# A change to a kernel

A Trainium2 kernel in raw Bass. Each change is traced through the code before it is run; then its result is given, and at the end why.

## The inputs

From the reference program:

~~~python
D_MODEL = 1024
BATCH = 1
SEQ = 1024
DEPTH = 1
CONV_CH = D_MODEL // 2
CONV_K = 3
N_HEADS = 8
HEAD_DIM = (D_MODEL // 2) // N_HEADS
N_KV_HEADS = 2
GQA = N_HEADS // N_KV_HEADS
N_BRANCH = 3
CMP_BLOCK = 32
CMP_STRIDE = 16
CMP_HIDDEN = 256
SEL_BLOCK = 64
SEL_TOP = 16
WINDOW = 512
Q_BLOCK = 128
D_FF = ((8 * D_MODEL // 3 + 255) // 256) * 256
NORM_EPS = 1e-6
kernel_name = "hymba_conv_nsa_alibi_block"
_drawn_inputs = setup_inputs
def setup_inputs(seed: int = 0) -> dict:
    key = jax.random.key(seed)
    ks = jax.random.split(key, 20)
    nrm = jax.random.normal
    d_in = sum(_proj_sizes())
    f = jnp.float32
    return {
        "x": nrm(ks[0], (BATCH, SEQ, D_MODEL), f),
        "norm1_g": 1.0 + 0.1 * nrm(ks[1], (DEPTH, D_MODEL), f),
        "w_in": nrm(ks[2], (DEPTH, D_MODEL, d_in), f) * D_MODEL ** -0.5,
        "conv_w": nrm(ks[3], (DEPTH, CONV_K, CONV_CH), f) * CONV_K ** -0.5,
        "k_cmp_pos": 0.1 * nrm(ks[4], (DEPTH, CMP_BLOCK, HEAD_DIM), f),
        "k_cmp_w1": nrm(ks[5], (DEPTH, CMP_BLOCK * HEAD_DIM, CMP_HIDDEN), f) * (CMP_BLOCK * HEAD_DIM) ** -0.5,
        "k_cmp_w2": nrm(ks[6], (DEPTH, CMP_HIDDEN, HEAD_DIM), f) * CMP_HIDDEN ** -0.5,
        "v_cmp_pos": 0.1 * nrm(ks[7], (DEPTH, CMP_BLOCK, HEAD_DIM), f),
        "v_cmp_w1": nrm(ks[8], (DEPTH, CMP_BLOCK * HEAD_DIM, CMP_HIDDEN), f) * (CMP_BLOCK * HEAD_DIM) ** -0.5,
        "v_cmp_w2": nrm(ks[9], (DEPTH, CMP_HIDDEN, HEAD_DIM), f) * CMP_HIDDEN ** -0.5,
        "gn_conv_g": 1.0 + 0.1 * nrm(ks[10], (DEPTH, CONV_CH), f),
        "gn_nsa_g": 1.0 + 0.1 * nrm(ks[11], (DEPTH, N_HEADS * HEAD_DIM), f),
        "w_out": nrm(ks[12], (DEPTH, CONV_CH + N_HEADS * HEAD_DIM, D_MODEL), f) * (CONV_CH + N_HEADS * HEAD_DIM) ** -0.5,
        "norm2_g": 1.0 + 0.1 * nrm(ks[13], (DEPTH, D_MODEL), f),
        "w_gate": nrm(ks[14], (DEPTH, D_MODEL, D_FF), f) * D_MODEL ** -0.5,
        "w_up": nrm(ks[15], (DEPTH, D_MODEL, D_FF), f) * D_MODEL ** -0.5,
        "w_down": nrm(ks[16], (DEPTH, D_FF, D_MODEL), f) * D_FF ** -0.5,
        "norm_f_g": 1.0 + 0.1 * nrm(ks[17], (D_MODEL,), f),
    }
def setup_inputs(seed=0):
    import zlib
    import numpy as np
    out = dict(_drawn_inputs(seed))
    spreads = {}
    factors = {'k_cmp_pos': 8.0}
    for name, (base, spread) in spreads.items():
        noise = np.random.default_rng([zlib.crc32(name.encode()), seed]).standard_normal(out[name].shape)
        drawn = base * np.exp(spread * noise) if base else spread * noise
        out[name] = __import__('jax').numpy.asarray(drawn.astype(out[name].dtype))
    for name, factor in factors.items():
        out[name] = (out[name] * factor).astype(out[name].dtype)
    return out
~~~

## The kernel

This version passes the check below. Parts that the changes do not touch are left out, as marked.

~~~python
from contextlib import ExitStack
import concourse.bass as bass
from concourse import mybir
P = 128
SEQ, DM = 1024, 1024
NT = SEQ // P
KD = DM // P
HALVES, HT = 2, NT // 2
HN = HT * P
CONV = 512
CT = CONV // P
NH, HD, NKV, GQA = 8, 64, 2, 4
CMP_BLOCK, CMP_STRIDE, CMP_HID = 32, 16, 256
NC = (SEQ - CMP_BLOCK) // CMP_STRIDE + 1
NB = NKV * NC
LP = CMP_BLOCK // 2
SEL_BLOCK, SEL_TOP = 64, 16
assert SEQ // SEL_BLOCK <= SEL_TOP
WIN_T = 4
WINDOW = WIN_T * P
DFF = 2816
FT = DFF // P
EPS = 1e-6
NBR = 3
NGATE = NH * NBR
D_IN = 3 * CONV + NH * HD + 6 * NKV * HD + NGATE
Q0 = 3 * CONV
KC0, VC0, KS0, VS0, KW0, VW0 = (Q0 + NH * HD + P * n for n in range(6))
QT = NH * HD // P
FIRST_COLS = [Q0 + P * t for t in range(QT)] + [KS0, KW0, VS0, VW0, KC0, VC0]
N_FIRST = len(FIRST_COLS)
N_IN = N_FIRST + 3 * CT + 1
GATE0 = P - NGATE
ACT_EV = N_FIRST + CT + 1
DVE_EV = N_FIRST + 2 * CT
PIECES = [(0, 8), (8, 8), (16, FT - 16)]
NPC = len(PIECES)
CMP_PC = 4
W_CMP = HALVES * N_IN
W_BACK = W_CMP + 2 * CMP_PC
N_OUT = HALVES * KD
N_FFN = 2 * FT + NPC * KD
W_END = W_BACK + N_OUT + HALVES * N_FFN
MASKED = -1.0e38
CMP, SEL, WIN = range(NBR)
FLOOR = -1.0e30
SLOTS = 8
UNITS = NT * NKV
CMP_AT = SEQ + WINDOW + P
KiB = 1024
def key_tiles(i):
    j0 = max(0, i - WIN_T)
    sel = [(0, j, P * j) for j in range(i + 1)]
    win = [(1, j, P * (i + 1) + P * (j - j0)) for j in range(j0, i + 1)]
    return sel + win + [(2, 0, P * (i + 1) + P * (i + 1 - j0))]
KTS = [key_tiles(u // NKV) for u in range(UNITS)]
KT_BASE = [sum(len(k) for k in KTS[:u]) for u in range(UNITS + 1)]
ITEMS = 2 * GQA
N_ITEMS = ITEMS * UNITS
BEATS = ITEMS + 2
N_KT = KT_BASE[UNITS]
GROUP_END = [KT_BASE[u] + max(q for q, (b, _, _) in enumerate(KTS[u]) if b == br)
             for u in range(UNITS) for br in range(NBR)]
GROUP_START = [0] + [e + 1 for e in GROUP_END[:-1]]
def slot_of(n):
    return (n + GQA) % SLOTS
def beat_tiles(u, b):
    n = len(KTS[u])
    return range(KT_BASE[u] + n * b // BEATS, KT_BASE[u] + n * (b + 1) // BEATS)
def unit_of(kt):
    return max(u for u in range(UNITS) if KT_BASE[u] <= kt)
def rows_of(kt):
    u = unit_of(kt)
    return NC if KTS[u][kt - KT_BASE[u]][0] == 2 else P
def groups_ending(kt):
    return [g for g in range(NBR * UNITS) if GROUP_END[g] == kt]
def hymba_block(nc, x, norm1_g, w_in, conv_w, k_cmp_pos, k_cmp_w1, k_cmp_w2, v_cmp_pos, v_cmp_w1,
                v_cmp_w2, gn_conv_g, gn_nsa_g, w_out, norm2_g, w_gate, w_up, w_down, norm_f_g, out):
    f32, f32r = mybir.dt.float32, mybir.dt.float32r
    ALU = mybir.AluOpType
    ACT = mybir.ActivationFunctionType
# ... lines 82 to 95 left out
    with ctx:
        origin = (nc.sbuf_base + 31) // 32 * 32
        limit = nc.sbuf_usable_end
        def at(name, offset, shape, dt=f32):
            size = 4
            for n in shape[1:]:
                size *= n
            assert origin + offset + size <= limit, (name, origin + offset + size - limit)
            return nc.alloc_sbuf_tensor_at(name, shape, dt, offset=origin + int(offset))
        def sem(name):
            return ctx.enter_context(nc.semaphore(name))
        place = [0]
        def small(name, shape, dt=f32):
            size = 4
            for n in shape[1:]:
                size *= n
            t = at(name, place[0], shape, dt)
            place[0] += (size + 31) // 32 * 32
            assert place[0] <= 8 * KiB, place[0]
            return t
# ... lines 116 to 152 left out
        useq = at("useq", 194 * KiB, [P, CT, HN + 2])
        junk1 = at("junk1", 203 * KiB, [P, DM])
        csq = at("csq", 198 * KiB, [P, 2, HN])
        crms = at("crms", 202 * KiB, [P, SEQ])
        ks = at("ks", 128 * KiB, [P, 2, 2, NKV, SEQ], f32r)
        blk = at("blk", 160 * KiB, [P, LP, NB])
        bhi = at("bhi", 168 * KiB, [P, LP, NB], f32r)
        blo = at("blo", 176 * KiB, [P, LP, NB], f32r)
        hid = at("hid", 184 * KiB, [P, 4, CMP_HID])
        hidT = at("hidT", 188 * KiB, [P, 2, NB])
        dsel = at("dsel", 189 * KiB, [P, SEQ])
        dwin = at("dwin", 193 * KiB, [P, WINDOW + P])
        dcmp = at("dcmp", 195.5 * KiB, [P, NT, NC])
        probs = at("probs", 72 * KiB, [P, SLOTS, CMP_AT + HD])
        pthi = at("pthi", 160 * KiB, [P, 2, GQA * P], f32r)
        ptlo = at("ptlo", 164 * KiB, [P, 2, GQA * P], f32r)
        osb = at("osb", 168 * KiB, [P, 2, GQA * P])
        parts = at("parts", 198 * KiB, [P, 2, NBR, GQA * HD])
        nsa = at("nsa", 172 * KiB, [P, NT, NH * HD])
        gnsa = at("gnsa", 204 * KiB, [P, NH * HD])
        junk2 = at("junk2", 126 * KiB, [P, NH * HD])
        mhi = at("mhi", 24 * KiB, [P, HALVES, KD, HN], f32r)
        mlo = at("mlo", 128 * KiB, [P, HALVES, KD, HN], f32r)
        nnsa = [at("nnsa0", 144 * KiB, [P, 2, NH * HD]),
                at("nnsa1", 56 * KiB, [P, 2, NH * HD])]
        junk3 = at("junk3", 60 * KiB, [P, NH * HD])
        res = [at("res0", 188 * KiB, [P, HT, DM]),
               at("res1", 172 * KiB, [P, HT, DM])]
        yT = at("yT", 100 * KiB, [P, 2, HN])
# ... lines 182 to 189 left out
        psum = ctx.enter_context(nc.psum_tensor("psum", [P, 8, 512], f32))
# ... lines 191 to 200 left out
        tr = sem("tr")
# ... lines 202 to 218 left out
        c_done = sem("c_done")
# ... lines 220 to 238 left out
        pt_lo = sem("pt_lo")
        pv = sem("pv")
# ... lines 241 to 245 left out
        gn_in = sem("gn_in")
# ... lines 247 to 249 left out
        s_n = sem("s_n")
# ... lines 251 to 262 left out
        def raw(ap):
            return ap.bitcast(f32)
        def slot(w):
            return w % 2
        def w_of(hf, stage):
            return W_BACK + {"out": KD * hf, "glu": N_OUT + N_FFN * hf, "down": N_OUT + N_FFN * hf + 2 * FT}[stage]
        @block.sync
        def _(sp):
            def load_w(w, par, src, cols=1024):
                sp.wait_ge(w_lo, w - 1)
                sp.dma_start(wraw[:, par, 0:cols].rearrange("p (k m) -> p k m", m=src.shape[2]), src)\
                    .then_inc(w_in_sem[par], 16)
            def cols_of(k):
                if k < N_FIRST:
                    return FIRST_COLS[k]
                if k == N_IN - 1:
                    return D_IN - P
                c, n = divmod(k - N_FIRST, 3)
                return P * c + (CONV, 2 * CONV, 0)[n]
            def store(hf):
                for t in range(HT):
                    sp.wait_ge(fin, HT * hf + t + 1)
                    sp.dma_start(out_t[:, HT * hf + t, :], res[hf][:, t, :]).then_inc(stored, 16)
# ... lines 286 to 323 left out
            for hf in range(HALVES):
                for k in range(N_IN):
# ... lines 326 to 328 left out
                    if (hf, k) in ((0, 18), (0, 19), (1, 1), (1, 2)):
                        t = HT + k - 18 if hf == 0 else HT + 1 + k
                        sp.wait_ge(tr, 2 * (t - 1))
                        sp.dma_start(xin[:, t % 2, :], x_t[:, t, :]).then_inc(x_in[t % 2], 16)
                    if k >= 2:
# ... lines 334 to 337 left out
            for br in range(2):
                for part in range(2):
                    for g in range(NKV):
                        for d in range(2):
                            sp.dma_start(raw(ks[HD * d:HD * (d + 1), br, part, g, :]),
                                         raw(kT[HD * g:HD * (g + 1), br, part, :])).then_inc(ks_out, 16)
            for n in range(2):
                for pc in range(CMP_PC):
                    w = W_CMP + CMP_PC * n + pc
                    load_w(w, slot(w), w1_k[n][:, 4 * pc:4 * pc + 4, :])
            sp.wait_ge(c_done, HALVES * CT)
            sp.dma_start(gnsa[:, :], gn_nsa_g[0].partition_broadcast(P)).then_inc(gn_in, 16)
            def out_tile(m):
                w = W_BACK + m
                c = P * (m % KD)
                load_w(w, slot(w), w_out_k[:, :, c:c + P])
            sp.wait_ge(pt, KT_BASE[UNITS - 1])
            for m in range(2):
                out_tile(m)
            sp.wait_ge(sel_read, UNITS * GQA)
            sp.wait_ge(wc_read, UNITS * GQA)
            sp.dma_start(res[0][:, 0:2, :], x_t[:, 0:2, :]).then_inc(res_in[0], 16)
            for m in range(2, 4):
                out_tile(m)
            sp.wait_ge(o_done, UNITS)
            sp.dma_start(res[0][:, 2:HT, :], x_t[:, 2:HT, :]).then_inc(res_in[0], 16)
            for m in range(4, 6):
                out_tile(m)
            sp.wait_ge(s_n, NT)
            sp.dma_start(res[1][:, :, :], x_t[:, HT:NT, :]).then_inc(res_in[1], 16)
            sp.wait_ge(cm_lo, HALVES * CT)
            sp.dma_start(g2[:, :], norm2_g[0].partition_broadcast(P)).then_inc(g2_in, 16)
            sp.dma_start(gf[:, :], norm_f_g.partition_broadcast(P)).then_inc(g2_in, 16)
            for m in range(6, KD):
                out_tile(m)
            w0 = w_of(1, "out")
            with sp.Fori(0, KD // 2) as mm:
                for d in range(2):
                    load_w(mm * 2 + (w0 + d), slot(w0 + d), w_out_k[:, :, ds(mm * (2 * P) + P * d, P)])
            for hf in range(HALVES):
                w0 = w_of(hf, "glu")
                with sp.Fori(0, FT) as f:
                    for d, src in enumerate((w_gate_k, w_up_k)):
                        load_w(f * 2 + (w0 + d), slot(w0 + d), src[:, :, ds(f * P, P)])
# ... lines 382 to 390 left out
            store(1)
            sp.wait_ge(stored, 16 * NT)
        @block.gpsimd
        def _(pool):
            def w_lo_of(w, par, cols=1024):
                pool.wait_ge(w_hi, w + 1)
                pool.tensor_tensor(wlo[:, par, 0:cols], wraw[:, par, 0:cols], raw(whi[:, par, 0:cols]),
                                   ALU.subtract).then_inc(w_lo, 1)
# ... lines 399 to 430 left out
            pool.affine_select(out=dwin[:, :], in_=dwin[:, :], compare_op=ALU.is_ge, fill=MASKED,
                               base=WINDOW, pattern=[[-1, WINDOW + P]], channel_multiplier=1).then_inc(pool_own, 1)
            pool.affine_select(out=dcmp[:, :, :], in_=dcmp[:, :, :], compare_op=ALU.is_ge, fill=MASKED,
                               base=1 - CMP_BLOCK, pattern=[[P, NT], [-CMP_STRIDE, NC]],
                               channel_multiplier=1).then_inc(consts, 1)
            pool.wait_ge(pool_own, 7)
            pool.affine_select(out=dwin[:, :], in_=dwin[:, :], compare_op=ALU.is_ge, fill=MASKED,
                               base=-1, pattern=[[1, WINDOW + P]], channel_multiplier=-1).then_inc(consts, 1)
            for w in range(W_CMP, W_BACK):
                w_lo_of(w, slot(w))
            def conv_lo(hf, c):
                pool.wait_ge(cm_hi, CT * hf + c + 1)
                pool.tensor_tensor(mlo[:, hf, c, :], convT[:, c, HN * hf:HN * (hf + 1)], raw(mhi[:, hf, c, :]),
                                   ALU.subtract).then_inc(cm_lo, 1)
            for u in range(UNITS):
                if u == UNITS - 1:
                    for c in range(CT):
                        conv_lo(0, c)
                    for w in range(W_BACK, W_BACK + 2):
                        w_lo_of(w, slot(w))
                i, g = divmod(u, NKV)
                o = nsa[:, i, GQA * HD * g:GQA * HD * (g + 1)]
                pool.wait_ge(o_part, NBR * (u + 1))
                pool.tensor_tensor(o, parts[:, u % 2, 2, :], parts[:, u % 2, 0, :], ALU.add).then_inc(pool_own, 1)
                pool.wait_ge(pool_own, 8 + u)
                pool.tensor_tensor(o, o, parts[:, u % 2, 1, :], ALU.add).then_inc(o_done, 1)
            pool.wait_ge(tr, TR_NSA + HT)
            for m in range(2, 2 + CT):
                w_lo_of(W_BACK + m, slot(W_BACK + m))
                conv_lo(1, m - 2)
            with pool.Fori(2 + CT, N_OUT, 2) as k:
                for d in range(2):
                    w_lo_of(k + (W_BACK + d), slot(W_BACK + d))
            for hf in range(HALVES):
                w0 = w_of(hf, "glu")
                with pool.Fori(0, 2 * FT, 2) as k:
                    for d in range(2):
                        w_lo_of(k + (w0 + d), slot(w0 + d))
                w0 = w_of(hf, "down")
                with pool.Fori(0, KD // 2) as mm:
# ... lines 471 to 475 left out
        def _(act):
            def w_hi_of(w, par, pairs, cols=1024):
                act.wait_ge(w_in_sem[par], pairs * 16)
                act.activation(whi[:, par, 0:cols], wraw[:, par, 0:cols], ACT.Copy).then_inc(w_hi, 1)
            def next_w(w, pairs, cols=1024, par=None):
                act.wait_ge(w_used, w - 1)
                w_hi_of(w, slot(w) if par is None else par, pairs, cols)
            def norm_tile(hf, t, n):
                act.wait_ge(x_in[n % 2], 16 * (n // 2 + 1))
                act.activation(junk1[:, :], xin[:, n % 2, :], ACT.Square, accum_out=ssq[:, n:n + 1])\
                    .then_inc(x_sq, 1)
                act.wait_ge(x_ms, 2 * n + 1)
                act.activation(rms[:, n:n + 1], ssq[:, n:n + 1], ACT.Sqrt).then_inc(x_sq, 1)
            def norm_hi(t, n):
                for b in range(2):
                    act.wait_ge(tr, 2 * n + b + 1)
                    act.activation(uhi[:, 4 * b:4 * b + 4, P * t:P * (t + 1)],
                                   psum[:, 2 * (n % 2) + b, :].rearrange("p (k m) -> p k m", m=P),
                                   ACT.Copy).then_inc(tr_hi, 1)
# ... lines 495 to 565 left out
            for n in range(2):
# ... lines 567 to 583 left out
                if n == 0:
                    act.activation(kcc[:, 0, :, 0:NC], psum[:, 3, 0:NB].rearrange("p (g m) -> p g m", g=NKV),
                                   ACT.Copy).then_inc(cc_hi, 1)
                else:
                    act.activation(vcc[0:NC, :, 0:HD],
                                   psum[0:NC, 3, 0:P].rearrange("p (g d) -> p g d", g=NKV),
                                   ACT.Copy).then_inc(cc_hi, 1)
            def exp_item(m):
                n, wc = divmod(m, 2)
                i, s = n // GQA // NKV, slot_of(n)
                n_sel, n_win = P * (i + 1), P * min(i + 1, WIN_T + 1)
                act.wait_ge(wc_read if wc else sel_read, n + 1)
                cols = ((WIN, n_sel, n_win), (CMP, n_sel + n_win, NC)) if wc else ((SEL, 0, n_sel),)
                for br, c0, cn in cols:
                    ins = act.activation(probs[:, s, c0:c0 + cn], probs[:, s, c0:c0 + cn], ACT.Exp, scale=-1.0,
                                         bias=nmax[:, s, br:br + 1], accum_out=rsum[:, s, br:br + 1])
                ins.then_inc(exped, 1)
            def outputs(g):
                act.wait_ge(pv, GROUP_END[g] + 1)
                act.activation(osb[:, g % 2, :], psum[:, 6 + g % 2, :], ACT.Copy).then_inc(o_sb, 1)
            def hi_tile(kt):
                rows = rows_of(kt)
                act.wait_ge(pt, kt + 1)
                if kt >= 2:
                    act.wait_ge(pv, kt - 1)
                act.activation(pthi[0:rows, kt % 2, :], psum[0:rows, 4 + kt % 2, :], ACT.Copy)\
                    .then_inc(pt_hi, 1)
                for g in groups_ending(kt - 1):
                    outputs(g)
            def square(k, src, col, junk):
                if k:
                    act.wait_ge(s_sq, k)
                act.activation(junk, src, ACT.Square, accum_out=ssq[:, col:col + 1]).then_inc(s_sq, 1)
            def root(ms, c0, c1):
                act.wait_ge(s_ms, ms)
                act.activation(rms[:, c0:c1], ssq[:, c0:c1], ACT.Sqrt).then_inc(s_sq, 1)
            def conv_hi(hf, c):
                act.activation(mhi[:, hf, c, :], convT[:, c, HN * hf:HN * (hf + 1)], ACT.Copy).then_inc(cm_hi, 1)
            def nsa_hi(t):
                act.wait_ge(tr, TR_NSA + t + 1)
                c = P * (t % HT)
                act.activation(mhi[:, t // HT, CT:KD, c:c + P], psum[:, t % 2, :].rearrange("p (k m) -> p k m", m=P),
                               ACT.Copy).then_inc(tr_hi, 1)
            def beside_last(b):
                if b == 0:
                    root(1, 0, NT - 1)
                    act.wait_ge(qk_wc, UNITS * GQA)
                if 1 <= b <= CT:
                    conv_hi(0, b - 1)
                if 3 <= b < 3 + HT:
                    nsa_hi(b - 3)
                if b in (7, 8):
                    w = W_BACK + b - 7
                    next_w(w, w // 2 + 1)
# ... lines 638 to 642 left out
                        hi_tile(kt)
                    if b < ITEMS and u + 1 < UNITS:
                        exp_item(ITEMS * (u + 1) + b)
                    if u == UNITS - 1:
                        beside_last(b)
                if u >= NKV and u % NKV == 0:
                    i = u // NKV - 1
                    act.wait_ge(o_done, u)
                    square(i, nsa[:, i, :], i, junk2[:, :])
            for g in groups_ending(N_KT - 1):
                outputs(g)
            def copy_y(n, par, bank):
                act.wait_ge(y_tr, n - 1)
                act.activation(yT[:, par, :], psum[:, bank, :], ACT.Copy).then_inc(y_sb, 1)
            def h_square(k, src, t):
                square(sq_base(k) + t, src[:, t, :], HT * (k % 2) + t, nrm[:, 1, :])
            def h_root(k):
                c0 = HT * (k % 2)
                root(ms_base(k) + 1, c0, c0 + HT)
            def h_hi(hf, t):
                for b in range(2):
                    act.wait_ge(tr, tr_h(hf) + 2 * t + b + 1)
                    act.activation(vhi[:, 4 * b:4 * b + 4, P * t:P * (t + 1)],
                                   psum[:, 2 * (t % 2) + b, :].rearrange("p (k m) -> p k m", m=P),
                                   ACT.Copy).then_inc(tr_hi, 1)
            for n in range(N_OUT):
                w = W_BACK + n
# ... lines 670 to 674 left out
                else:
                    act.activation(yT[:, n, :], psum[:, 4 + n, :], ACT.Copy).then_inc(y_sb, 1)
                if n == 0:
                    act.wait_ge(o_done, UNITS)
# ... lines 679 to 695 left out
            for hf in range(HALVES):
                w0, f0 = w_of(hf, "glu"), FT * hf
                def silu_of(f, par):
                    act.activation(silu[:, par, :], psum[:, 2 * par, :], ACT.Silu).then_inc(sil, 1)
                def glu_step(f, par, first):
                    a = w0 + 1
                    act.wait_ge(w_used, f * 2 + (a - 1))
                    w_hi_of(f * 2 + a, slot(a), f + (a // 2 + 1))
                    if not first:
                        silu_of(f - 1, 1 - par)
                    b = w0 + 2
                    act.wait_ge(w_used, f * 2 + (b - 1))
                    w_hi_of(f * 2 + b, slot(b), f + (b // 2 + 1))
                    if not first:
                        act.wait_ge(glu, f + f0)
                        act.activation(hhi[:, ds(f - 1, 1), :],
                                       silu[:, 1 - par:2 - par, :], ACT.Copy).then_inc(g_hi, 1)
                glu_step(0, 0, True)
                if hf:
                    act.wait_ge(y_add, N_OUT + KD)
                    for t in range(HT):
                        h_square(2, res[0], t)
                glu_step(1, 1, False)
                if hf:
                    h_root(2)
                with act.Fori(2, FT, 2) as f:
                    for d in range(2):
                        act.wait_ge(g_lo, f + (f0 + d - 2))
                        glu_step(f + d, d, False)
                act.wait_ge(w_used, w0 + 2 * FT)
                act.wait_ge(g_lo, f0 + FT - 2)
                silu_of(FT - 1, 1)
                act.wait_ge(glu, f0 + FT)
                act.activation(hhi[:, FT - 1, :], silu[:, 1, :], ACT.Copy).then_inc(g_hi, 1)
                w0, y0 = w_of(hf, "down"), N_OUT + KD * hf
                act.wait_ge(g_lo, f0 + FT)
# ... lines 732 to 762 left out
        def _(pe):
            def mm3(bank_ap, w_ap_hi, w_ap_lo, x_hi, x_lo, first, last):
                pe.matmul(bank_ap, w_ap_hi, x_hi, start=first, stop=False)
                pe.matmul(bank_ap, w_ap_hi, x_lo, start=False, stop=False)
                return pe.matmul(bank_ap, w_ap_lo, x_hi, start=False, stop=last)
            def dense(par, bank, xh, xl, k0=0, nk=KD, first=True, last=True):
                for k in range(nk):
                    c = slice(P * k, P * (k + 1))
                    ins = mm3(psum[:, bank, :], whi[:, par, c], wlo[:, par, c], xh[:, k0 + k, :], xl[:, k0 + k, :],
                              first and k == 0, last and k == nk - 1)
                return ins
# ... lines 774 to 874 left out
            def scores(m):
                n, wc = divmod(m, 2)
                u, j = divmod(n, GQA)
                i, g = divmod(u, NKV)
                q = qs[:, GQA * g + j, P * i:P * (i + 1)]
                n_sel, n_win = P * (i + 1), P * min(i + 1, WIN_T + 1)
                def against(br, bank, start_key, keys):
                    for c in range(0, keys, 512):
                        cn = min(512, keys - c)
                        o = psum[:, bank + c // 512, 0:cn]
                        for part in range(2):
                            ins = pe.matmul(o, q, ks[:, br, part, g, start_key + c:start_key + c + cn],
                                            start=part == 0, stop=part == 1)
                    return ins
                if n:
                    pe.wait_ge(wc_read if wc else sel_read, n)
                if wc:
                    against(1, 2, n_sel - n_win, n_win)
                    for part in range(2):
                        ins = pe.matmul(psum[:, 3, P:P + NC + 1], q, kcc[:, part, g, :],
                                        start=part == 0, stop=part == 1)
                    ins.then_inc(qk_wc, 1)
                else:
                    against(0, 0, 0, n_sel).then_inc(qk_sel, 1)
            def transposes(kt):
                u = unit_of(kt)
                col, rows = KTS[u][kt - KT_BASE[u]][2], rows_of(kt)
                if kt == KT_BASE[u]:
                    pe.wait_ge(exped, ITEMS * (u + 1))
                if kt >= 2:
                    pe.wait_ge(pt_lo, kt - 1)
                for j in range(GQA):
                    s = slot_of(GQA * u + j)
                    ins = pe.transpose(psum[0:rows, 4 + kt % 2, P * j:P * (j + 1)], probs[:, s, col:col + rows],
                                       ident[:, :])
                ins.then_inc(pt, 1)
            def values(kt):
                u = unit_of(kt)
                br, t, _ = KTS[u][kt - KT_BASE[u]]
                g, rows, group = u % NKV, rows_of(kt), NBR * u + br
                v = vcc[0:rows, g, :] if br == 2 else vs[:, br, t, g, :]
                pe.wait_ge(pt_lo, kt + 1)
                first, last = kt == GROUP_START[group], kt == GROUP_END[group]
                if first and group >= 2:
                    pe.wait_ge(o_part, group - 1)
                o = psum[:, 6 + group % 2, :]
                pe.matmul(o, v, pthi[0:rows, kt % 2, :], start=first, stop=False)
                pe.matmul(o, v, ptlo[0:rows, kt % 2, :], start=False, stop=last).then_inc(pv, 1)
                for e in groups_ending(kt - 1):
                    folded(e)
            def folded(g):
                pe.wait_ge(o_sb, g + 1)
                for j in range(GQA):
                    ins = pe.matmul(psum[:, 6 + g % 2, HD * j:HD * (j + 1)], osb[:, g % 2, P * j:P * (j + 1)],
                                    fold[:, :], start=True, stop=True)
                ins.then_inc(o_tok, 1)
            pe.wait_ge(consts, CONSTS_ALL)
# ... lines 932 to 939 left out
            def nsa_turn(t):
                pe.wait_ge(s_n, t + 1)
                pe.wait_ge(tr_lo, TR_NSA + t - 1)
                for k in range(CT):
                    ins = pe.transpose(psum[:, t % 2, P * k:P * (k + 1)],
                                       nnsa[t // HT][:, t % 2, P * k:P * (k + 1)], ident[:, :])
                ins.then_inc(tr, 1)
            for u in range(UNITS):
                for b in range(BEATS):
                    m = ITEMS * (u + 1) + b + 1
                    if b < ITEMS and m < N_ITEMS:
                        scores(m)
                    for kt in beat_tiles(u, b):
                        transposes(kt)
                        if kt:
                            values(kt - 1)
                    if u == UNITS - 1 and 2 <= b < 2 + HT:
                        nsa_turn(b - 2)
            values(N_KT - 1)
            def turn(n, par):
                pe.wait_ge(y_sb, n + 1)
                for t in range(HT):
                    ins = pe.transpose(psum[:, 6 + par, P * t:P * (t + 1)], yT[:, par, P * t:P * (t + 1)],
                                       ident[:, :])
                ins.then_inc(y_tr, 1)
            def project(n, par, hf):
                pe.wait_ge(w_lo, n + (W_BACK + 1))
                dense(slot(W_BACK + par), 4 + par, mhi[:, hf], mlo[:, hf]).then_inc(w_used, 1)
            def h_turn(hf, t):
                pe.wait_ge(s_n, NT + HT * hf + t + 1)
                for b in range(2):
                    n = tr_h(hf) + 2 * t + b
                    pe.wait_ge(tr_lo, n - 3 if t >= 2 else tr_h(hf))
                    for k in range(4):
                        ins = pe.transpose(psum[:, 2 * (t % 2) + b, P * k:P * (k + 1)],
                                           nrm[:, t % 2, P * (4 * b + k):P * (4 * b + k + 1)], ident[:, :])
                    ins.then_inc(tr, 1)
            pe.wait_ge(tr_lo, TR_NSA + HT)
            pe.wait_ge(tr_hi, TR_NSA + HT)
            pe.wait_ge(cm_lo, CT)
            project(0, 0, 0)
# ... lines 981 to 996 left out
            def out_step(n, par):
                pe.wait_ge(y_sb, n - 1)
                project(n, par, 1)
                pe.wait_ge(y_add, n - 3)
                turn(n - 2, par)
# ... lines 1002 to 1028 left out
                def down(m, e):
                    pe.wait_ge(y_sb, m + (y0 + e - 1))
                    for n, (k0, nk) in enumerate(PIECES):
                        d = NPC * e + n
                        pe.wait_ge(w_lo, m * NPC + (w0 + d + 1))
                        dense(slot(w0 + d), 4 + e, hhi, hlo, k0, nk, n == 0, n == NPC - 1).then_inc(w_used, 1)
                def down_step(m, e):
                    down(m, e)
                    pe.wait_ge(y_add, m + (y0 + e - 3))
                    turn(m + (y0 + e - 2), e)
# ... lines 1039 to 1052 left out
        def _(dve):
            class Own:
                n = 0
            def did(ins):
                ins.then_inc(own, 1)
                Own.n += 1
            def settle():
                dve.wait_ge(own, Own.n)
# ... lines 1061 to 1065 left out
                def norm_tile(t):
                    n = HT * hf + t
                    dve.wait_ge(x_sq, 2 * n + 1)
                    dve.tensor_scalar(ssq[:, n:n + 1], ssq[:, n:n + 1], 1.0 / DM, EPS, ALU.mult, ALU.add)\
                        .then_inc(x_ms, 1)
                    dve.wait_ge(x_sq, 2 * n + 2)
                    dve.reciprocal(inv[:, n:n + 1], rms[:, n:n + 1]).then_inc(x_ms, 1)
                    dve.wait_ge(x_ms, 2 * n + 2)
                    if n == 0:
                        dve.wait_ge(vecs, 16)
                    dve.scalar_tensor_tensor(xin[:, n % 2, :], xin[:, n % 2, :], inv[:, n:n + 1], g1b[:, :],
                                             ALU.mult, ALU.mult).then_inc(x_n, 1)
                def norm_lo(t):
                    n = HT * hf + t
                    for b in range(2):
                        dve.wait_ge(tr_hi, 2 * n + b + 1)
                        sl = (slice(None), slice(4 * b, 4 * b + 4), slice(P * t, P * (t + 1)))
                        dve.tensor_tensor(ulo[sl], psum[:, 2 * (n % 2) + b, :].rearrange("p (k m) -> p k m", m=P),
                                          raw(uhi[sl]), ALU.subtract).then_inc(tr_lo, 1)
# ... lines 1085 to 1146 left out
            def norm_conv():
                for hf in range(HALVES):
                    cr = crms[:, HN * hf:HN * (hf + 1)]
                    dve.wait_ge(c_rt, hf + 1)
                    did(dve.reciprocal(cr, cr))
                    settle()
                    for c in range(CT):
                        ct = convT[:, c, HN * hf:HN * (hf + 1)]
                        dve.scalar_tensor_tensor(ct, ct, gconv[:, c:c + 1], cr, ALU.mult, ALU.mult)\
                            .then_inc(c_done, 1)
# ... lines 1157 to 1209 left out
                def one(br, col, cols, src, dist):
                    return dve.tensor_tensor_reduce(
                        out=probs[:, s, col:col + cols], in0=src, in1=dist, scale=-slope, scalar=-FLOOR,
                        op0=ALU.add, op1=ALU.min, accum_out=nmax[:, s, br:br + 1])
# ... lines 1214 to 1222 left out
            def weigh(u):
                i, g = divmod(u, NKV)
                s = slice(slot_of(GQA * u), slot_of(GQA * u) + GQA)
                dve.wait_ge(exped, ITEMS * (u + 1))
                did(dve.tensor_scalar(rsafe[:, s, :], rsum[:, s, :], 1e-30, None, ALU.max))
                settle()
                did(dve.reciprocal(rinv[:, s, :], rsafe[:, s, :]))
                settle()
                did(dve.tensor_tensor(wgt[:, s, :], rinv[:, s, :],
                                      gates[:, i, NBR * GQA * g:NBR * GQA * (g + 1)]
                                      .rearrange("p (h b) -> p h b", b=NBR), ALU.mult))
                settle()
            def weighed(gr):
                u, br = divmod(gr, NBR)
                s0 = slot_of(GQA * u)
                w = wgt[:, s0:s0 + GQA, (SEL, WIN, CMP)[br]].unsqueeze(2).broadcast_to([P, GQA, HD])
                dve.wait_ge(o_tok, gr + 1)
                if u >= 2:
                    dve.wait_ge(o_done, u - 1)
                dve.tensor_tensor(parts[:, u % 2, br, :].rearrange("p (h d) -> p h d", d=HD),
                                  psum[:, 6 + gr % 2, 0:GQA * HD].rearrange("p (h d) -> p h d", d=HD), w,
                                  ALU.mult).then_inc(o_part, 1)
            def lo_tile(kt):
                rows = rows_of(kt)
                dve.wait_ge(pt_hi, kt + 1)
                dve.tensor_tensor(ptlo[0:rows, kt % 2, :], psum[0:rows, 4 + kt % 2, :],
                                  raw(pthi[0:rows, kt % 2, :]), ALU.subtract).then_inc(pt_lo, 1)
                for gr in groups_ending(kt - 2):
                    weighed(gr)
            def mean(c0, c1, width, squares):
                dve.wait_ge(s_sq, squares)
                dve.tensor_scalar(ssq[:, c0:c1], ssq[:, c0:c1], 1.0 / width, EPS, ALU.mult, ALU.add)\
                    .then_inc(s_ms, 1)
            def inverse(steps, c0, c1, roots):
                dve.wait_ge(s_sq, roots)
                dve.reciprocal(inv[:, c0:c1], rms[:, c0:c1]).then_inc(s_ms, 1)
                dve.wait_ge(s_ms, steps)
            def nsa_norm(t):
                if t % HT >= 2:
                    dve.wait_ge(tr, TR_NSA + t - 1)
                dve.scalar_tensor_tensor(nnsa[t // HT][:, t % 2, :], nsa[:, t, :], inv[:, t:t + 1], gnsa[:, :],
                                         ALU.mult, ALU.mult).then_inc(s_n, 1)
            def nsa_lo(t):
                dve.wait_ge(tr_hi, TR_NSA + t + 1)
                c = P * (t % HT)
                dve.tensor_tensor(mlo[:, t // HT, CT:KD, c:c + P],
                                  psum[:, t % 2, :].rearrange("p (k m) -> p k m", m=P),
                                  raw(mhi[:, t // HT, CT:KD, c:c + P]), ALU.subtract).then_inc(tr_lo, 1)
            def beside_last(b):
                if b == 0:
                    inverse(2, 0, NT - 1, NT)
                    dve.wait_ge(gn_in, 16)
                    dve.wait_ge(qk_wc, UNITS * GQA)
                if 1 <= b < 1 + HT:
                    nsa_norm(b - 1)
                if 3 <= b < 3 + HT:
                    nsa_lo(b - 3)
# ... lines 1280 to 1285 left out
                for b in range(BEATS):
                    if b < ITEMS and u + 1 < UNITS:
                        masked(ITEMS * (u + 1) + b)
                    if b == 0:
                        weigh(u)
                    for kt in beat_tiles(u, b):
                        lo_tile(kt)
                    if u == UNITS - 1:
                        beside_last(b)
            for kt in range(N_KT - 2, N_KT):
                for gr in groups_ending(kt):
                    weighed(gr)
            def h_mean(k):
                c0 = HT * (k % 2)
                mean(c0, c0 + HT, DM, sq_base(k) + HT)
            def h_inverse(k):
                c0 = HT * (k % 2)
                inverse(ms_base(k) + 2, c0, c0 + HT, sq_base(k) + HT + 1)
            def h_norm(hf, t):
                if t >= 2:
                    dve.wait_ge(tr, tr_h(hf) + 2 * (t - 1))
                c = HT * hf + t
                dve.scalar_tensor_tensor(nrm[:, t % 2, :], res[hf][:, t, :], inv[:, c:c + 1], g2[:, :],
                                         ALU.mult, ALU.mult).then_inc(s_n, 1)
            def h_lo(hf, t):
                for b in range(2):
                    dve.wait_ge(tr_hi, tr_h(hf) + 2 * t + b + 1)
                    sl = (slice(None), slice(4 * b, 4 * b + 4), slice(P * t, P * (t + 1)))
                    dve.tensor_tensor(vlo[sl], psum[:, 2 * (t % 2) + b, :].rearrange("p (k m) -> p k m", m=P),
                                      raw(vhi[sl]), ALU.subtract).then_inc(tr_lo, 1)
            def add_y(n, par, dst):
                dve.wait_ge(y_tr, n + 1)
                dve.tensor_tensor(dst, dst, psum[:, 6 + par, :].rearrange("p (t m) -> p t m", t=HT), ALU.add)\
                    .then_inc(y_add, 1)
            def add_col(n):
                c = P * (n % KD)
                hf = n // KD % HALVES
                add_y(n, n % 2, res[hf][:, :, c:c + P])
            def final(hf, t):
                c = HT * hf + t
                dve.scalar_tensor_tensor(res[hf][:, t, :], res[hf][:, t, :], inv[:, c:c + 1], gf[:, :],
                                         ALU.mult, ALU.mult).then_inc(fin, 1)
# ... lines 1328 to 1357 left out
                def glu_of(f, par):
                    dve.wait_ge(sil, f + (f0 + 1))
                    dve.wait_ge(w_used, f * 2 + (w0 + 2))
                    dve.tensor_tensor(silu[:, par, :], silu[:, par, :], psum[:, 2 * par + 1, :], ALU.mult)\
                        .then_inc(glu, 1)
                    dve.wait_ge(g_hi, f + (f0 + 1))
                    dve.tensor_tensor(hlo[:, ds(f, 1), :], silu[:, par:par + 1, :], raw(hhi[:, ds(f, 1), :]),
                                      ALU.subtract).then_inc(g_lo, 1)
# ... lines 1366 to 1397 left out
CONSTS_FIRST = 2 + CT + 2
CONSTS_ALL = CONSTS_FIRST + 3
VECS = 16 * (1 + 1 + 3 + 2 * 3)
TR_NSA = 2 * NT
def sq_base(k):
    return NT + 2 + (HT + 1) * k
def ms_base(k):
    return 4 + 2 * k
def tr_h(hf):
    return TR_NSA + NT + 2 * HT * hf
_INS = ["x", "norm1_g", "w_in", "conv_w", "k_cmp_pos", "k_cmp_w1", "k_cmp_w2", "v_cmp_pos", "v_cmp_w1",
        "v_cmp_w2", "gn_conv_g", "gn_nsa_g", "w_out", "norm2_g", "w_gate", "w_up", "w_down", "norm_f_g"]
def kernel(**inputs):
# ... lines 1411 to 1415 left out
    for name in _INS:
        a = np.ascontiguousarray(inputs[name])
        arrays[f"in_{name}"] = a
        args.append(nc.dram_tensor(f"in_{name}", a.shape, mybir.dt.from_np(a.dtype), kind="ExternalInput").ap())
    args.append(nc.dram_tensor("out_h", (1, SEQ, DM), mybir.dt.float32, kind="ExternalOutput").ap())
# ... lines 1421 to 1424 left out
~~~

## The check

Each version is built for the chip and then run in the instruction-level simulator with its race detector on. The run must end, and the outputs must be finite and agree with the reference within bounds. A version can fail by a data race, a semaphore race, a deadlock, NaN or inf, wrong values, a read of memory that it has not written, or a refusal by the build. The simulator fills memory that was never written with NaN and refuses most reads of bytes that still belong to an earlier tile.

## Change 1, to the kernel above

~~~diff
--- before.py
+++ after.py
@@ -57,8 +57,9 @@
 KT_BASE = [sum(len(k) for k in KTS[:u]) for u in range(UNITS + 1)]
 ITEMS = 2 * GQA
 N_ITEMS = ITEMS * UNITS
-BEATS = ITEMS + 2
+BEATS = ITEMS + 1
 N_KT = KT_BASE[UNITS]
+LAG = 2
 GROUP_END = [KT_BASE[u] + max(q for q, (b, _, _) in enumerate(KTS[u]) if b == br)
              for u in range(UNITS) for br in range(NBR)]
 GROUP_START = [0] + [e + 1 for e in GROUP_END[:-1]]
@@ -159,17 +160,17 @@
         bhi = at("bhi", 168 * KiB, [P, LP, NB], f32r)
         blo = at("blo", 176 * KiB, [P, LP, NB], f32r)
         hid = at("hid", 184 * KiB, [P, 4, CMP_HID])
-        hidT = at("hidT", 188 * KiB, [P, 2, NB])
-        dsel = at("dsel", 189 * KiB, [P, SEQ])
-        dwin = at("dwin", 193 * KiB, [P, WINDOW + P])
-        dcmp = at("dcmp", 195.5 * KiB, [P, NT, NC])
+        hidT = at("hidT", 206.5 * KiB, [P, 2, NB])
+        dsel = at("dsel", 188 * KiB, [P, SEQ])
+        dwin = at("dwin", 192 * KiB, [P, WINDOW + P])
+        dcmp = at("dcmp", 194.5 * KiB, [P, NT, NC])
         probs = at("probs", 72 * KiB, [P, SLOTS, CMP_AT + HD])
-        pthi = at("pthi", 160 * KiB, [P, 2, GQA * P], f32r)
-        ptlo = at("ptlo", 164 * KiB, [P, 2, GQA * P], f32r)
+        pthi = [at(f"pthi{n}", k * KiB, [P, GQA * P], f32r) for n, k in enumerate((160, 162, 204.5))]
+        ptlo = [at(f"ptlo{n}", k * KiB, [P, GQA * P], f32r) for n, k in enumerate((164, 166, 202.5))]
         osb = at("osb", 168 * KiB, [P, 2, GQA * P])
-        parts = at("parts", 198 * KiB, [P, 2, NBR, GQA * HD])
+        parts = at("parts", 196.5 * KiB, [P, 2, NBR, GQA * HD])
         nsa = at("nsa", 172 * KiB, [P, NT, NH * HD])
-        gnsa = at("gnsa", 204 * KiB, [P, NH * HD])
+        gnsa = at("gnsa", 148 * KiB, [P, NH * HD])
         junk2 = at("junk2", 126 * KiB, [P, NH * HD])
         mhi = at("mhi", 24 * KiB, [P, HALVES, KD, HN], f32r)
         mlo = at("mlo", 128 * KiB, [P, HALVES, KD, HN], f32r)
@@ -345,8 +346,6 @@
                 for pc in range(CMP_PC):
                     w = W_CMP + CMP_PC * n + pc
                     load_w(w, slot(w), w1_k[n][:, 4 * pc:4 * pc + 4, :])
-            sp.wait_ge(c_done, HALVES * CT)
-            sp.dma_start(gnsa[:, :], gn_nsa_g[0].partition_broadcast(P)).then_inc(gn_in, 16)
             def out_tile(m):
                 w = W_BACK + m
                 c = P * (m % KD)
@@ -356,6 +355,7 @@
                 out_tile(m)
             sp.wait_ge(sel_read, UNITS * GQA)
             sp.wait_ge(wc_read, UNITS * GQA)
+            sp.dma_start(gnsa[:, :], gn_nsa_g[0].partition_broadcast(P)).then_inc(gn_in, 16)
             sp.dma_start(res[0][:, 0:2, :], x_t[:, 0:2, :]).then_inc(res_in[0], 16)
             for m in range(2, 4):
                 out_tile(m)
@@ -454,11 +454,12 @@
                 pool.tensor_tensor(o, parts[:, u % 2, 2, :], parts[:, u % 2, 0, :], ALU.add).then_inc(pool_own, 1)
                 pool.wait_ge(pool_own, 8 + u)
                 pool.tensor_tensor(o, o, parts[:, u % 2, 1, :], ALU.add).then_inc(o_done, 1)
-            pool.wait_ge(tr, TR_NSA + HT)
-            for m in range(2, 2 + CT):
+            for m in range(2, KD):
                 w_lo_of(W_BACK + m, slot(W_BACK + m))
-                conv_lo(1, m - 2)
-            with pool.Fori(2 + CT, N_OUT, 2) as k:
+                if m >= CT:
+                    pool.wait_ge(s_n, NT)
+                    conv_lo(1, m - CT)
+            with pool.Fori(KD, N_OUT, 2) as k:
                 for d in range(2):
                     w_lo_of(k + (W_BACK + d), slot(W_BACK + d))
             for hf in range(HALVES):
@@ -604,11 +605,11 @@
             def hi_tile(kt):
                 rows = rows_of(kt)
                 act.wait_ge(pt, kt + 1)
-                if kt >= 2:
-                    act.wait_ge(pv, kt - 1)
-                act.activation(pthi[0:rows, kt % 2, :], psum[0:rows, 4 + kt % 2, :], ACT.Copy)\
+                if kt >= 3:
+                    act.wait_ge(pv, kt - 2)
+                act.activation(pthi[kt % 3][0:rows, :], psum[0:rows, 4 + kt % 2, :], ACT.Copy)\
                     .then_inc(pt_hi, 1)
-                for g in groups_ending(kt - 1):
+                for g in groups_ending(kt - LAG):
                     outputs(g)
             def square(k, src, col, junk):
                 if k:
@@ -649,8 +650,9 @@
                     i = u // NKV - 1
                     act.wait_ge(o_done, u)
                     square(i, nsa[:, i, :], i, junk2[:, :])
-            for g in groups_ending(N_KT - 1):
-                outputs(g)
+            for kt in range(N_KT - LAG, N_KT):
+                for g in groups_ending(kt):
+                    outputs(g)
             def copy_y(n, par, bank):
                 act.wait_ge(y_tr, n - 1)
                 act.activation(yT[:, par, :], psum[:, bank, :], ACT.Copy).then_inc(y_sb, 1)
@@ -715,9 +717,8 @@
                     act.wait_ge(y_add, N_OUT + KD)
                     for t in range(HT):
                         h_square(2, res[0], t)
+                    h_root(2)
                 glu_step(1, 1, False)
-                if hf:
-                    h_root(2)
                 with act.Fori(2, FT, 2) as f:
                     for d in range(2):
                         act.wait_ge(g_lo, f + (f0 + d - 2))
@@ -918,8 +919,8 @@
                 if first and group >= 2:
                     pe.wait_ge(o_part, group - 1)
                 o = psum[:, 6 + group % 2, :]
-                pe.matmul(o, v, pthi[0:rows, kt % 2, :], start=first, stop=False)
-                pe.matmul(o, v, ptlo[0:rows, kt % 2, :], start=False, stop=last).then_inc(pv, 1)
+                pe.matmul(o, v, pthi[kt % 3][0:rows, :], start=first, stop=False)
+                pe.matmul(o, v, ptlo[kt % 3][0:rows, :], start=False, stop=last).then_inc(pv, 1)
                 for e in groups_ending(kt - 1):
                     folded(e)
             def folded(g):
@@ -951,11 +952,12 @@
                         scores(m)
                     for kt in beat_tiles(u, b):
                         transposes(kt)
-                        if kt:
-                            values(kt - 1)
+                        if kt >= LAG:
+                            values(kt - LAG)
                     if u == UNITS - 1 and 2 <= b < 2 + HT:
                         nsa_turn(b - 2)
-            values(N_KT - 1)
+            for kt in range(N_KT - LAG, N_KT):
+                values(kt)
             def turn(n, par):
                 pe.wait_ge(y_sb, n + 1)
                 for t in range(HT):
@@ -1245,9 +1247,9 @@
             def lo_tile(kt):
                 rows = rows_of(kt)
                 dve.wait_ge(pt_hi, kt + 1)
-                dve.tensor_tensor(ptlo[0:rows, kt % 2, :], psum[0:rows, 4 + kt % 2, :],
-                                  raw(pthi[0:rows, kt % 2, :]), ALU.subtract).then_inc(pt_lo, 1)
-                for gr in groups_ending(kt - 2):
+                dve.tensor_tensor(ptlo[kt % 3][0:rows, :], psum[0:rows, 4 + kt % 2, :],
+                                  raw(pthi[kt % 3][0:rows, :]), ALU.subtract).then_inc(pt_lo, 1)
+                for gr in groups_ending(kt - LAG - 1):
                     weighed(gr)
             def mean(c0, c1, width, squares):
                 dve.wait_ge(s_sq, squares)
@@ -1292,7 +1294,7 @@
                         lo_tile(kt)
                     if u == UNITS - 1:
                         beside_last(b)
-            for kt in range(N_KT - 2, N_KT):
+            for kt in range(N_KT - LAG - 1, N_KT):
                 for gr in groups_ending(kt):
                     weighed(gr)
             def h_mean(k):
~~~

### Trace

Step 1. Inventory, in diff order.
- `BEATS` goes from 10 to 9, and `LAG = 2` is new.
- `hidT`, `dsel`, `dwin`, `dcmp`, `parts` and `gnsa` move. `pthi` and `ptlo` become lists of three buffers.
- SP: the `c_done` wait goes, and the `gnsa` DMA moves behind the `sel_read` and `wc_read` waits.
- Pool tail: `tr >= TR_NSA + HT` goes, the loop becomes m = 2..7, and `conv_lo(1, m - CT)` runs for m >= 4 behind `s_n >= NT`. The Fori starts at KD.
- ACT: `hi_tile` waits `pv >= kt - 2`, `outputs` lags by 2 with a two-tile tail, and `h_root(2)` moves ahead of `glu_step(1, ...)`.
- PE: `values` lags by 2 and its tail has two calls.
- DVE: `lo_tile` uses `kt % 3`, `weighed` lags by 3, and its tail covers three tiles.

Step 2. BEATS = 9. Does any work fall off the end? Beats are 0..8. ACT's `beside_last` uses 1..4, 3..6 and `b in (7, 8)`; PE's `nsa_turn` uses 2..5; DVE's printed parts use at most 6. `beat_tiles(u, 8)` ends at KT_BASE[u] + n*9//9, so every tile is covered. Nothing printed is dropped.

Step 3. Addresses. `dsel` 188-192, `dwin` 192-194.5, `dcmp` 194.5 plus 8*63*4 = 2016 B to about 196.47, `parts` 196.5-202.5, `ptlo2` 202.5-204.5, `pthi2` 204.5-206.5, `hidT` 206.5 KiB = 211456 plus 1008 = 212464 B. Against 208 KiB = 212992 B that leaves 528 B before `origin` is counted. The values of `sbuf_base` and `sbuf_usable_end` are not printed, so the exact total cannot be formed; about 208 KiB usable is the Trainium skill's SBUF figure. The attention buffers do not overlap one another.
Old tenants: `crms` 202-206 is read by DVE in `norm_conv`. ACT writes `pthi[2]` only after `pt >= 3`, which follows `exped`, which follows `sel_read`/`wc_read` from DVE's masking. The exact position of `norm_conv` against masking is left out, but `parts` already shared these bytes in the same period.

Step 4. Three-buffer pipeline. kt = 0: ACT writes `pthi[0]`, DVE writes `ptlo[0]`, no `values`. kt = 2: PE transposes into bank 4 after `pt_lo >= 1`, so `lo_tile(0)` has read that bank; then `values(0)` waits `pt_lo >= 1`. kt = 3: ACT overwrites `pthi[0]` after `pv >= 1`, meaning `values(0)` has finished. DVE's `ptlo[0]` write waits `pt_hi >= 4`, which lies behind the same `pv`. Does ACT wait on something PE issues too late? `hi_tile(kt)` needs `values(kt - 3)`, issued in PE's trip kt - 1. That closes.

Step 5. Group handling. Unit 0 has tiles 0, 1, 2, one per group. `outputs(0)` is called in `hi_tile(2)` and needs `pv >= 1`; `values(0)` follows `transposes(2)`, so it arrives. `folded(0)` sits in `values(1)`, trip 3, and needs `o_sb >= 1`: supplied. `values(2)`, group 2, trip 4, needs `o_part >= 1`: `weighed(0)` is in `lo_tile(3)` and needs `o_tok >= 1`, issued in trip 3. That is met. At the end, PE's tail does N_KT-2 and N_KT-1, ACT's tail outputs groups ending in the last two tiles, and DVE's tail covers three. Each group is served exactly once.
`osb[g % 2]`: `outputs(g)` waits for `pv` of GROUP_END[g], which PE issues after `folded(g - 2)`. No overwrite occurs early.

Step 6. `gnsa` at 148-150 lies inside `ks` (128-160) and inside `mlo[1, 2]` (144 + 2*2). Can the DMA hit live `ks`? SP first waits `sel_read` and `wc_read` at 64 each, so every score matmul has finished and been read. DVE waits `gn_in >= 16` before `nsa_norm`. `conv_lo(1, 2)` overwrites it only after `s_n >= 8`, when all eight `nsa_norm` calls are complete. `nnsa0` (144-148) lies under `mlo[1, 0:2]`; `nsa_norm(7)` waited `tr >= TR_NSA + 6`, so its four transposes are done even without the removed `tr` wait. These overlaps are ordered.

Step 7. The new Pool tail. N_IN = 10 + 12 + 1 = 23, W_CMP = 46, W_BACK = 54. What does each trip need?
- m = 2: `w_hi >= 57`, SP's load of tile 2. No convolution.
- m = 3: `w_hi >= 58`.
- m = 4: `w_hi >= 59`, then `s_n >= 8`, `conv_lo(1, 0)`: cm_lo = 5 (four came from unit 15).
- m = 5: `w_hi >= 60`, `conv_lo(1, 1)`: cm_lo = 6.
- m = 6: `w_lo_of(60)` waits `w_hi >= 61`, before `conv_lo(1, 2)`.
- m = 7: `w_hi >= 62`, before `conv_lo(1, 3)`, which would bring cm_lo to 8.
Earlier, `conv_lo(1, 3)` followed `w_lo_of(W_BACK + 5)`, so cm_lo reached 8 needing only tile 5.

Step 8. Where do tiles 6 and 7 come from? SP, unchanged: `for m in range(4, 6): out_tile(m)`, then `sp.wait_ge(s_n, NT)`, the `res[1]` DMA, `sp.wait_ge(cm_lo, HALVES * CT)`, that is cm_lo >= 8, then `g2` and `gf`, and only then `for m in range(6, KD): out_tile(m)`. The load of w = 60 is therefore behind cm_lo >= 8.
ACT turns w = 60 into `whi` through `w_hi_of`, whose `act.wait_ge(w_in_sem[par], pairs * 16)` needs 31 even-slot loads = 496, and the 31st is w = 60 itself. The call in the `N_OUT` loop is left out, but the printed helpers tie each `w_hi` to its load, and the printed back stage issues w = 60 nowhere else.
So the cycle is: SP waits for cm_lo = 8; Pool, at cm_lo = 6, waits for w_hi = 61; ACT waits for the load of w = 60; SP has not issued it. `cm_lo` is incremented only in `conv_lo`, on Pool. Nothing breaks the cycle on any schedule.

Step 9. Is this point reached? `s_n >= 8` comes from DVE's `nsa_norm`, which needs nothing from the blocked part of Pool. Tiles 2..5 need `w_lo >= w - 1`, fed by trips m = 2..4, and `w_used` from PE's first `project` calls, whose waits include `cm_lo >= CT` = 4, already met. PE can consume early tiles, then stops at the w_lo that tile 6 needs.

Step 10. `h_root(2)` before `glu_step(1, ...)`: it needs `s_ms` from DVE's `h_mean(2)`, whose place is left out. This lies in the second half's GLU, well after step 8.

Step 11. Weighing. The attention changes close on printed waits. The SBUF total is near the limit but not shown to exceed it. The cycle among SP's cm_lo wait, Pool's `w_lo_of(60)` and ACT's input wait is certain and is met in the out-projection before any output is stored. The forecast is a hang.

Verdict before the run: it deadlocks (chance of passing: 3 in 100).

### Result

The version deadlocked.

~~~text
DeadlockException: Deadlock detected!
simulate(): machine quiescent with 47 timeline(s) still parked — deadlock:
  core 0 I-2168: parked on SemWait { wait: SyncWait { sync_type: semaphore, id: 100, ant_name: Some("w_arrived0"), wait_mode: sem_ge_imm, wait_value: Some(496), wait_reg: None }, receive_overhead_ns: 8 }
  core 0 I-375: parked on SemWait { wait: SyncWait { sync_type: semaphore, id: 166, ant_name: Some("cm_lo"), wait_mode: sem_ge_imm, wait_value: Some(8), wait_reg: None }, receive_overhead_ns: 0 }
  core 0 I-5988: parked on SemWait { wait: SyncWait { sync_type: semaphore, id: 103, ant_name: Some("w_lo"), wait_mode: sem_ge_imm, wait_value: Some(61), wait_reg: None }, receive_overhead_ns: 29 }
~~~

## Trying a fix

Step 8 found it: `w_arrived0` at 496 is ACT's input wait, `cm_lo` at 8 is SP's, and `w_lo` at 61 is PE's `project(6)`. All four second-half `conv_lo` calls must precede `w_lo_of(W_BACK + 6)`, yet follow `s_n >= NT`. Pool's tail decides that order.

~~~diff
--- before.py
+++ after.py
@@ -457,7 +457,8 @@
             for m in range(2, KD):
                 w_lo_of(W_BACK + m, slot(W_BACK + m))
-                if m >= CT:
+                if CT <= m < CT + 2:
                     pool.wait_ge(s_n, NT)
-                    conv_lo(1, m - CT)
+                    for c in range(2 * (m - CT), 2 * (m - CT) + 2):
+                        conv_lo(1, c)
             with pool.Fori(KD, N_OUT, 2) as k:
                 for d in range(2):
~~~

Trips 4 and 5 now bring `cm_lo` to 6 and 8 before tile 6 is asked for, so SP passes its wait. PE's wait for 61 shows that Pool already passed `s_n >= NT` in trip 4, and the original kernel also had eight conversions after tile 5. The main risk is `h_root(2)`: if the left-out DVE code runs `h_mean(2)` after `glu_of(0, ...)`, a second deadlock was hidden. A pass is more likely. Chance of passing: 71 in 100.

The patched version passed the check.

The pass confirms the cycle as the fault; the patched version was not run on a chip. The patch cures it and gives up spreading the four conversions over trips 4 to 7. "must precede" holds only for SP's order as written: issuing tiles 6 and 7 before the `cm_lo` wait would break the cycle too. "yet follow `s_n >= NT`" is false of `conv_lo(1, 3)`, at 150-152 KiB, clear of `gnsa` and `nnsa0`. It is also more than `conv_lo(1, 0)` and `conv_lo(1, 1)` need: of those two buffers they overwrite only `nnsa0`, whose four transposes `tr >= TR_NSA + HT` covers.

## Why change 1 failed

The rule: in streams that run in order, a wait must not stand ahead of the issue of something that its own increments need. The code's wait order decides the case. A chip would hang too (not run): the Trainium skill's page on debugging hangs names an unsatisfiable set of semaphore waits as a usual cause.

The trace in hindsight. The forecast was right, and by the true cause: step 8 decided it, with step 7's counts.

Step 3 is false where it says "`parts` already shared these bytes": old `parts` ended at 204 KiB, so it shared only 202-204 of `crms`. The new `pthi2`, at 204.5-206.5, takes in 204.5-206 of `crms`, where old `gnsa` (204-206) sat behind the removed `c_done` wait. The position of `norm_conv` stays left out.

Step 9 is false in "fed by trips m = 2..4": tile 5 needs w_lo >= 58, which trip m = 3 gives. Trip m = 4 gives 59, for tile 6.

Step 11 is too strong in "The attention changes close on printed waits": the place of `norm_conv` and the last group's `folded` call are left out.

Step 8 rested partly on ACT's left-out `N_OUT` call; the 496 in the message confirms it. The patched version's pass settles, for the simulator, the moves and lags of steps 3 to 6, and step 10's open place of `h_mean(2)`: the moved `h_root(2)` does not deadlock.

To carry over. When work that increments a semaphore is moved behind a wait, check whether what that wait needs is issued, directly or through other streams, only after a wait for a count that the moved work must supply.
